# A change to a kernel

A Trainium2 kernel in raw Bass. Each change is traced through the code before it is run; then its result is given, and at the end why.

## The inputs

From the reference program:

~~~python
D_MODEL = 2048
BATCH = 1
SEQ = 256
DEPTH = 2
ROPE_THETA = 10000.0
RMS_EPS = 1e-6
DIFF_SUBLN_EPS = 1e-5
A_HEAD_DIM = 128
A_HEADS = D_MODEL // 256
A_WIDTH = A_HEADS * A_HEAD_DIM
MOBA_BLOCK = 256
MOBA_TOPK = 3
MOBA_Q_CHUNK = 64
B_HEAD_DIM = 128
B_HEADS = D_MODEL // 512
B_WIDTH = 2 * B_HEADS * B_HEAD_DIM
DENSE_Q_BLOCK = 128
EVEN_IN = 3 * A_WIDTH + 3 * B_WIDTH
EVEN_OUT = A_WIDTH + B_WIDTH
C_HEAD_DIM = 64
C_Q_HEADS = D_MODEL // C_HEAD_DIM
C_KV_HEADS = C_Q_HEADS // 8
C_WINDOW = 128
C_Q_WIDTH = C_Q_HEADS * C_HEAD_DIM
C_KV_WIDTH = C_KV_HEADS * C_HEAD_DIM
ODD_IN = C_Q_WIDTH + 2 * C_KV_WIDTH
FFN_HIDDEN = -(-8 * D_MODEL // (3 * 256)) * 256
N_EVEN = (DEPTH + 1) // 2
N_ODD = DEPTH // 2
N_MOD = 6
kernel_name = "hybrid_moba_diff_swa_adaln_trunk"
_drawn_inputs = setup_inputs
def setup_inputs(seed: int = 0) -> dict:
    key = jax.random.key(seed)
    ks = jax.random.split(key, 17)
    def nrm(k, shape, s):
        return jax.random.normal(k, shape, jnp.float32) * s
    return {
        "x": nrm(ks[0], (BATCH, SEQ, D_MODEL), 1.0),
        "c": nrm(ks[1], (BATCH, D_MODEL), 1.0),
        "ada_w": nrm(ks[2], (DEPTH, D_MODEL, N_MOD * D_MODEL), 0.5 * D_MODEL ** -0.5),
        "ada_b": nrm(ks[3], (DEPTH, N_MOD * D_MODEL), 0.02),
        "ab_w_in": nrm(ks[4], (N_EVEN, D_MODEL, EVEN_IN), D_MODEL ** -0.5),
        "ab_w_out": nrm(ks[5], (N_EVEN, EVEN_OUT, D_MODEL), EVEN_OUT ** -0.5),
        "diff_lambda": nrm(ks[6], (N_EVEN, 4, B_HEAD_DIM), 0.1),
        "diff_subln": 1.0 + nrm(ks[7], (N_EVEN, 2 * B_HEAD_DIM), 0.02),
        "swa_w_in": nrm(ks[8], (N_ODD, D_MODEL, ODD_IN), D_MODEL ** -0.5),
        "swa_b_in": nrm(ks[9], (N_ODD, ODD_IN), 0.02),
        "swa_w_out": nrm(ks[10], (N_ODD, C_Q_WIDTH, D_MODEL), C_Q_WIDTH ** -0.5),
        "swa_b_out": nrm(ks[11], (N_ODD, D_MODEL), 0.02),
        "swa_sinks": nrm(ks[12], (N_ODD, C_Q_HEADS), 0.5),
        "ffn_w_in": nrm(ks[13], (DEPTH, D_MODEL, 2 * FFN_HIDDEN), D_MODEL ** -0.5),
        "ffn_w_out": nrm(ks[14], (DEPTH, FFN_HIDDEN, D_MODEL), FFN_HIDDEN ** -0.5),
        "final_norm": 1.0 + nrm(ks[15], (D_MODEL,), 0.02),
    }
def setup_inputs(seed=0):
    import zlib
    import numpy as np
    out = dict(_drawn_inputs(seed))
    spreads = {}
    factors = {'diff_subln': 8.0,
     'swa_b_in': 8.0,
     'swa_b_out': 8.0,
     'swa_sinks': 8.0,
     'final_norm': 2.741}
    for name, (base, spread) in spreads.items():
        noise = np.random.default_rng([zlib.crc32(name.encode()), seed]).standard_normal(out[name].shape)
        drawn = base * np.exp(spread * noise) if base else spread * noise
        out[name] = jnp.asarray(drawn.astype(out[name].dtype))
    for name, factor in factors.items():
        out[name] = (out[name] * factor).astype(out[name].dtype)
    return out
~~~

## The kernel

This version passes the check below. Parts that the changes do not touch are left out, as marked.

~~~python
# ... lines 1 to 3 stand in the diff
from concourse import mybir
ALU = mybir.AluOpType
ACT = mybir.ActivationFunctionType
F32 = mybir.dt.float32
F32R = mybir.dt.float32r
BF16 = mybir.dt.bfloat16
AX_X = mybir.AxisListType.X
ds = bass.ds
P = 128
D = 2048
SEQ = 256
TT = SEQ // P
NT = 512
KT = D // P
NB = D // NT
HID = 5632
HB = 256
ADA_COLS = 6 * D
RAW = 4
PAIRS = 4
# ... lines 24 to 31 left out
LO_CREDIT = 2 * RAW
USED_CREDIT = PAIRS
ADA_CREDIT = START_SLOTS
EVAC_CREDIT = 2
HT_CREDIT = 2
class Phase:
    def __init__(self, prev, n, blocks, pairs, ada, src=None, src0=0, evacs=None, lag=0):
        self.n, self.blocks, self.pairs, self.ada, self.lag = n, blocks, pairs, ada, lag
        self.evacs = blocks if evacs is None else evacs
        self.quads = blocks * pairs // 2
        self.src, self.src0 = src, src0
        self.quad0 = prev.quad0 + prev.n * prev.quads if prev else 0
        self.block0 = prev.block0 + prev.n * prev.evacs if prev else 0
# ... lines 45 to 49 left out
    def pair(self, i, p):
        return 2 * self.quad0 + i * (2 * self.quads) + p
# ... lines 52 to 61 left out
        last = max(u for u in range(self.quads) if u % RAW == t % RAW)
        return self.quads - last + t
    def used(self, i, b):
# ... lines 65 to 88 left out
C_PE = {0: "scores", 3: "pT01", 4: "pT23", 6: "out", 7: "yT"}
# ... lines 90 to 97 left out
AB_OUT_ORDER = [(b, p) for b in range(2) for p in range(6)] + [(b, p) for b in range(2) for p in (6, 7)] + \
               [(b, p) for b in range(2, 4) for p in range(8)]
C_OUT_ORDER = [(b, p) for b in range(4) for p in range(4)] + [(b, p) for b in range(4) for p in range(4, 8)]
# ... lines 101 to 106 left out
def kernel_program(nc, T):
# ... lines 108 to 116 left out
    AB_OUT = phase(1, 4, 8, 7, src="ab_out", lag=7)
    FFN = []
    C_KV = C_Q = C_OUT = None
    for layer in range(2):
# ... lines 121 to 129 left out
        if layer == 0:
            C_KV = phase(1, 1, 8, 0, src="swa_in")
            C_Q = phase(4, 1, 8, 0, src="swa_in", src0=4)
            C_OUT = phase(1, 4, 8, 0, src="swa_out", evacs=8)
    assert chain[-1].ada0 == 96
    with ExitStack() as ctx:
        def sb(name, shape, dt=F32):
            return ctx.enter_context(nc.sbuf_tensor(name, shape, dt))
        def sem(name):
            return ctx.enter_context(nc.semaphore(name))
# ... lines 140 to 142 left out
        hT_hi = sb("hT_hi", [P, KT, SEQ], F32R)
        hT_lo = sb("hT_lo", [P, KT, SEQ], F32R)
        raw = sb("raw", [P, RAW, 4, NT])
        w_hi = sb("w_hi", [P, PAIRS, 2, NT], F32R)
        w_lo = sb("w_lo", [P, PAIRS, 2, NT], F32R)
        ada_raw = sb("ada_raw", [P, ADA_RAW, 4, NT])
        spare = sb("spare", [P, 2048])
# ... lines 150 to 165 left out
        rstd = sb("rstd", [P, 8])
# ... lines 167 to 173 left out
        ps = ctx.enter_context(nc.psum_tensor("ps", [P, 8 * 512], F32))
        def bank(b, n=1):
            return ps[:, b * 512:(b + n) * 512]
# ... lines 177 to 189 left out
        kT_c = spare[:, :].rearrange("p (g s) -> p g s", g=8)
# ... lines 191 to 193 left out
        upd = work[:, 2048:3072].rearrange("p (t n) -> p t n", t=TT)
        bias_o = ada_raw[:, 0, 3, :]
        half_c = [ada_raw[:, 0, 1:3, :]] + [work[:, a:a + 1024].rearrange("p (t n) -> p t n", t=TT) for a in (2048, 3072, 0)]
        xn = work[:, :].rearrange("p (t n) -> p t n", t=TT)
        mod_row = mod[:, :, :, :].rearrange("p l v k -> p (l v k)")
        ada_slot = [ada_raw[:, 0, :, :].rearrange("p a n -> p (a n)"),
                    ada_raw[:, 1, :, :].rearrange("p a n -> p (a n)"), spare[:, :], gate[:, :]]
# ... lines 201 to 208 left out
        final_landed = sem("final_norm_landed")
# ... lines 210 to 214 left out
        lo_ready = sem("lo_ready")
        pair_used = sem("pair_used")
        evacuated = sem("evacuated")
        s_setup = sem("setup_done")
        s_silu_c = sem("silu_c_done")
        lam_exp = sem("lam_exp_done")
        ada_done = sem("ada_tile_done")
        mods_ready = sem("mods_ready")
        ssq_done = sem("ssq_done")
# ... lines 224 to 229 stand in the diff
        ms_half = [sem(f"mean_square_done{t}") for t in range(TT)]
        root_half = [sem(f"root_done{t}") for t in range(TT)]
        rstd_last = sem("rstd_done_last_tile")
        xn_dve = [sem(f"xn_done_dve{t}") for t in range(TT)]
        xn_act = sem("xn_done_act")
# ... lines 235 to 278 left out
        def _(sp):
# ... lines 280 to 288 left out
            def weights(ph, i, t):
                sp.wait_ge(lo_ready, LO_CREDIT + 2 * (ph.quad(i, t) - ph.raw_distance(t) + 1))
                sp.dma_start(raw[:, t % RAW, :, :].rearrange("p a n -> p (a n)"),
                             T[ph.src][ph.src0 + i * ph.quads + t]).then_inc(raw_landed[t % RAW], 16)
            def body(ph, i, first=False):
                for t in range(ph.quads):
                    weights(ph, i, t)
                    for a in ph.ada_after(t):
                        if ph is FFN[1][0][0] and first and a == 0:
                            sp.wait_ge(evacuated, EVAC_CREDIT + C_OUT.block0 + 5)
# ... lines 299 to 314 left out
            for n, ph in enumerate(chain):
                if ph is START or ph is AB0:
                    continue
                if chain[n - 1].quads % RAW:
                    sp.wait_ge(lo_ready, LO_CREDIT + 2 * ph.quad0)
                body(ph, 0, True)
                repeat(sp, 1, ph.n, lambda i: body(ph, i))
            for n in range(4):
                sp.wait_ge(xn_done, 4 + n + 1)
                half = slice(n % 2 * (D // 2), (n % 2 + 1) * (D // 2))
                sp.dma_start(T["out"][:, n // 2, half], xn[:, n // 2, half]).then_inc(out_landed, 16)
            sp.wait_ge(out_landed, 64)
        @block.gpsimd
        def _(pool):
            pool.sem_inc(lo_ready, LO_CREDIT)
            pool.sem_inc(pair_used, USED_CREDIT)
            pool.sem_inc(ada_done, ADA_CREDIT)
            pool.sem_inc(evacuated, EVAC_CREDIT)
# ... lines 333 to 339 left out
            for c in range(5):
                if c == 0:
                    pool.wait_ge(xT_done, 8)
                else:
                    pool.wait_ge(evacuated, EVAC_CREDIT + C_KV.block0 + c)
                pool.dma_start(bias_c, T["swa_b_in"][c].partition_broadcast(P)).then_inc(bias_landed, 16)
            for n in range(NB):
                if n:
                    pool.wait_ge(evacuated, EVAC_CREDIT + C_OUT.block0 + n)
                pool.dma_start(bias_o, T["swa_b_out"][n].partition_broadcast(P)).then_inc(bo_landed, 16)
            pool.wait_ge(evacuated, EVAC_CREDIT + FFN[1][0][1].block0)
            pool.dma_start(spare[:, :], T["final_norm"].partition_broadcast(P)).then_inc(final_landed, 16)
        @block.scalar
        def _(act):
            def hi(ph, i, p):
                t = p // 2
                if p % 2 == 0:
                    act.wait_ge(raw_landed[t % RAW], 16 * ph.raw_fills(i, t))
                act.wait_ge(pair_used, ph.pair(i, p) + 1)
                nc.scalar.activation(w_hi[:, p % PAIRS, :, :], raw[:, t % RAW, 2 * (p % 2):2 * (p % 2) + 2, :],
                                     ACT.Copy).then_inc(hi_ready, 1)
            def square_tile(j, t):
                return nc.scalar.activation(squared[:, t, ds(j * NT, NT)], x[:, t, ds(j * NT, NT)], ACT.Square,
                                            accum_out=squares[:, t, ds(j, 1)])
            def square(j, ready):
# ... lines 365 to 375 stand in the diff
                nc.scalar.activation(rstd[:, 3:4], ssq[:, 3:4], ACT.Sqrt).then_inc(root_half[1], 1)
                if n == 4:
                    return
                act.wait_ge(rstd_last, n)
                for c in range(2, 4):
                    nc.scalar.activation(xn[:, 1, c * NT:(c + 1) * NT], x[:, 1, c * NT:(c + 1) * NT], ACT.Copy,
                                         scale=rstd[:, 1:2]).then_inc(xn_act, 1)
            def norm_out(n, nxt):
                shift, scale = mod[:, n // 2, 3 * (n % 2), :], mod[:, n // 2, 3 * (n % 2) + 1, :]
                def modulate(c):
                    act.wait_ge(xT_done, 4 * (n - 1) + c + 1)
                    for k in range(2):
                        kt = 4 * c + k
                        o = ps[:, kt * SEQ:(kt + 1) * SEQ]
                        last = nc.scalar.activation(o, o, ACT.Identity, bias=shift[:, kt:kt + 1],
                                                    scale=scale[:, kt:kt + 1])
                    last.then_inc(mod_act, 1)
                def halve(c):
                    act.wait_ge(mod_act, 4 * (n - 1) + c + 1)
                    act.wait_ge(mod_dve, 4 * (n - 1) + c + 1)
                    nc.scalar.activation(xT_hi[:, 4 * c:4 * c + 4, :],
                                         bank(2 * c, 2).rearrange("p (k s) -> p k s", k=4), ACT.Copy).then_inc(xh_done, 1)
# ... lines 398 to 403 left out
                hi(nxt, 0, 2)
                hi(nxt, 0, 3)
# ... lines 406 to 408 left out
            def copy_qT(u):
                act.wait_ge(qT_done, u + 1)
                nc.scalar.activation(qT, bank(4, 2).rearrange("p (h s) -> p h s", h=4), ACT.Copy).then_inc(qT_copied, 1)
            def copy_kT(u):
                act.wait_ge(kT_done, u + 1)
                nc.scalar.activation(kT, bank(6, 2).rearrange("p (h s) -> p h s", h=4), ACT.Copy).then_inc(kT_copied, 1)
            def copy_v(u):
                act.wait_ge(pair_used, UNIT[u][0].used(UNIT[u][1], 2) if u else USED_CREDIT + AB0.pair(0, 22))
# ... lines 417 to 430 left out
            def copy_pT(dst, done):
                act.wait_ge(pT_done, done)
                nc.scalar.activation(dst, bank(7)[:, 0:384], ACT.Copy).then_inc(pT_act, 1)
            def sub_norm(u):
# ... lines 435 to 443 left out
                nc.scalar.activation(rstd[:, 4:8], ssq[:, 4:8], ACT.Sqrt).then_inc(sub_root, 1)
# ... lines 445 to 456 left out
            nc.scalar.activation(rstd[:, 2:4], ssq[:, 2:4], ACT.Sqrt).then_inc(root_done, 1)
            act.wait_ge(rstd_done, 1)
            def normalise(c):
                for t in range(TT):
                    last = nc.scalar.activation(xn[:, t, c * NT:(c + 1) * NT], x[:, t, c * NT:(c + 1) * NT], ACT.Copy,
                                                scale=rstd[:, t:t + 1])
                last.then_inc(xn_done, 1)
            normalise(0)
            for j in range(8):
# ... lines 466 to 470 left out
                for k in range(2):
                    kt = 2 * j + k
# ... lines 473 to 490 left out
            def ab_stage(stage, u, kind):
# ... lines 492 to 497 left out
                if stage == "norm" and kind == "B":
                    sub_norm(u)
                if stage == "hi":
                    y_hi(u, 4 * u, 4, 6)
            def ab(i, prev):
                for n in range(24):
                    if i > 1 or n:
                        hi(*UNIT[i], n)
# ... lines 506 to 518 left out
            for n in range(32):
                hi(AB_OUT, 0, n)
# ... lines 521 to 523 left out
                ab_stage(TAIL_ACT.get(n), 3, "B")
                if n in (19, 21, 29):
                    j = (19, 21, 29).index(n)
                    square(j, EVAC_CREDIT + AB_OUT.block0 + j + 1)
            def root_table():
# ... lines 529 to 537 stand in the diff
                def silu_step(ph, h0, j, b):
                    blk = ph.block0 + j
                    act.wait_ge(pair_used, USED_CREDIT + 2 * ph.quad0 + 8 * (j + 1))
                    act.wait_ge(evacuated, blk + 1)
                    nc.scalar.activation(silu[:, b, :, :],
                                         bank(2 * b, 2).rearrange("p (t n) -> p t n", t=TT)[:, :, 0:HB],
                                         ACT.Silu).then_inc(silu_done, 1)
                def hidden_hi(h0, j, b):
                    act.wait_ge(hidT_done, HT_CREDIT + h0 + j + 1)
                    nc.scalar.activation(hT_hi[:, ds(2 * j, 2), :], bank(4 + b).rearrange("p (k s) -> p k s", k=2),
                                         ACT.Copy).then_inc(hTh_done, 1)
                for s, (fin, fout) in enumerate(FFN[layer]):
                    def body(i, first=False):
                        for b in range(2):
                            for p in range(8):
                                if not (first and s == 0 and b == 0 and p < AHEAD):
                                    hi(fin, i, 8 * b + p)
                                if first and b == 0:
# ... lines 556 to 562 left out
                    def out_body(i, first=False):
                        for b in range(2):
                            for p in range(fout.pairs):
                                hi(fout, i, b * fout.pairs + p)
                                if first and b == 0:
# ... lines 568 to 571 left out
                                elif s == 2 and p == 5:
                                    square(2 * i + b - 1, EVAC_CREDIT + fout.block0 + 2 * i + b)
                    out_body(0, True)
                    repeat(act, 1, fout.n, out_body)
                    h0 += 2 * fin.n
            to_norm(1, AB_OUT, FFN[0][0][0])
# ... lines 578 to 581 left out
            def c_stages(g):
# ... lines 583 to 598 left out
                for c in range(4):
                    for half, at in ((0, 6), (1, 10)):
                        if g == 8 * (c + 1) + at:
                            act.wait_ge(qT_done, 5 + 2 * c + half)
                            nc.scalar.activation(qT[:, 2 * half:2 * half + 2, :],
                                                 bank(2).rearrange("p (h s) -> p h s", h=2), ACT.Copy).then_inc(qT_copied, 1)
# ... lines 605 to 619 left out
        def _(dve):
            tt = nc.vector.tensor_tensor
            stt = nc.vector.scalar_tensor_tensor
            def lo(ph, i, p):
                dve.wait_ge(hi_ready, ph.pair(i, p) + 1)
                tt(w_lo[:, p % PAIRS, :, :], raw[:, (p // 2) % RAW, 2 * (p % 2):2 * (p % 2) + 2, :],
                   w_hi[:, p % PAIRS, :, :].bitcast(F32), ALU.subtract).then_inc(lo_ready, 1)
            def tile(slot, q):
                nc.vector.scalar_tensor_tensor(
                    out=ada_slot[slot], in0=ada_slot[slot], scalar=1.0, in1=cond[:, :], op0=ALU.mult, op1=ALU.mult,
# ... lines 630 to 639 left out
            def with_bias(layer, vec, n):
                dve.drain()
                tt(mod[:, layer, vec:vec + n, :], mod[:, layer, vec:vec + n, :], ada_bias[:, layer, vec:vec + n, :],
                   ALU.add).then_inc(mods_ready, 1)
            def gate_row(n):
                dve.wait_ge(gate_spread, n + 1)
                nc.vector.tensor_copy(gate[:, :], bank(4, 4)).then_inc(gate_copied, 1)
                dve.drain()
            def first_norm():
                dve.wait_ge(ssq_done, 1)
                nc.vector.tensor_reduce(ssq[:, 0:2], squares[:, :, :], AX_X, ALU.add)
                dve.drain()
                nc.vector.tensor_scalar(ssq[:, 2:4], ssq[:, 0:2], 1.0 / D, RMS_EPS, ALU.mult, ALU.add).then_inc(ms_done, 1)
                dve.wait_ge(root_done, 1)
                nc.vector.reciprocal(rstd[:, 0:2], rstd[:, 2:4]).then_inc(rstd_done, 1)
                dve.drain()
            def mean_square(n, t):
                dve.wait_ge(ssq_half[t], n)
                nc.vector.tensor_reduce(ssq[:, t:t + 1], squares[:, t, :], AX_X, ALU.add)
                dve.drain()
                nc.vector.tensor_scalar(ssq[:, 2 + t:3 + t], ssq[:, t:t + 1], 1.0 / D, RMS_EPS, ALU.mult,
                                        ALU.add).then_inc(ms_half[t], 1)
            def inverse(n, t):
                dve.wait_ge(root_half[t], n)
                last = nc.vector.reciprocal(rstd[:, t:t + 1], rstd[:, 2 + t:3 + t])
                dve.drain()
                return last
# ... lines 667 to 693 stand in the diff
                    dve.wait_ge(xT_done, 4 * (n - 1) + c + 1)
                    for k in range(2, 4):
                        kt = 4 * c + k
                        o = ps[:, kt * SEQ:(kt + 1) * SEQ]
                        last = nc.vector.tensor_scalar(o, o, scale[:, kt:kt + 1], shift[:, kt:kt + 1], ALU.mult, ALU.add)
                    last.then_inc(mod_dve, 1)
                def rest(c):
                    dve.wait_ge(xh_done, 4 * (n - 1) + c + 1)
                    tt(xT_lo[:, 4 * c:4 * c + 4, :], bank(2 * c, 2).rearrange("p (k s) -> p k s", k=4),
                       xT_hi[:, 4 * c:4 * c + 4, :].bitcast(F32), ALU.subtract).then_inc(xl_done, 1)
                dve.drain()
# ... lines 705 to 709 left out
                lo(nxt, 0, 2)
                lo(nxt, 0, 3)
# ... lines 712 to 714 left out
            def rope(dst, src, table, t, heads, d):
                half = d // 2
# ... lines 717 to 719 left out
                tt(tmp[:, :, 0:half], src[:, :, half:d], sin[:, :, 0:half].broadcast_to([P, heads, half]), ALU.mult)
                tt(tmp[:, :, half:d], src[:, :, 0:half], sin[:, :, half:d].broadcast_to([P, heads, half]), ALU.mult)
                tt(dst, src, cos.broadcast_to([P, heads, d]), ALU.mult)
                dve.drain()
                last = tt(dst, dst, tmp, ALU.add)
                return last
            def ab_rope(i, b):
                if i:
                    dve.wait_ge(pair_used, UNIT[i][0].used(UNIT[i][1], b))
                else:
                    dve.wait_ge(pair_used, USED_CREDIT + AB0.pair(0, 23 + b))
                dst, slot = nat_k if b else nat, (i + b) % 2 if i else AB0_SLOT[b + 1]
                for t in range(TT):
                    last = rope(dst[:, t, :].rearrange("p (h d) -> p h d", h=4),
                                bank(2 * slot + t).rearrange("p (h d) -> p h d", h=4), rope_ab, t, 4, 128)
                    dve.drain()
                nc.vector.engine_nop().then_inc(evacuated, 1)
                nc.vector.engine_nop().then_inc(roped, 1)
            def tops(u, scale, c_at=None):
# ... lines 739 to 741 left out
                dve.drain()
                if c_at is None:
                    nc.vector.tensor_scalar(negtop[:, :, :], top[:, :, :], -scale, None, ALU.mult).then_inc(top_done, 1)
# ... lines 745 to 748 left out
                dve.drain()
                for t in range(TT):
                    tt(sinkd[:, t, :], sink, top[:, t, :], ALU.subtract)
                nc.vector.tensor_scalar(negtop[:, :, :], top[:, :, :], -1.0, None, ALU.mult).then_inc(top_done, 1)
            def recip(u, r=0, c=False):
                dve.wait_ge(probs_done, u + 1)
                if c:
                    tt(den[:, :, :], den[:, :, :], sinke[:, :, :], ALU.add)
                    dve.drain()
                nc.vector.reciprocal(rden[:, r, :, :], den[:, :, :])
                dve.drain()
            def combine(u):
# ... lines 761 to 766 left out
                dve.drain()
# ... lines 768 to 773 left out
            def copy_pT(dst, done, b):
                dve.wait_ge(pT_done, done)
                nc.vector.tensor_copy(dst, bank(b)[:, 0:384]).then_inc(pT_dve, 1)
            def y_out(u, kind, r=0):
                dve.wait_ge(o_done, u + 1)
                n, d = (4, 64) if kind == "C" else (4, 128)
                if kind == "B":
                    dve.wait_ge(sub_sq, u - 1)
                    nc.vector.tensor_scalar(ssq[:, 4:8], ssq[:, 4:8], 1.0 / 256, SUBLN_EPS, ALU.mult, ALU.add).then_inc(sub_ms, 1)
                    dve.wait_ge(sub_root, u - 1)
                    nc.vector.reciprocal(rstd[:, 4:8], rstd[:, 4:8])
                    dve.drain()
                    nc.vector.tensor_scalar(rstd[:, 4:8], rstd[:, 4:8], 1.0 - LAMBDA_INIT, None, ALU.mult)
                    dve.drain()
# ... lines 788 to 800 left out
            def y_lo(u, at, n, b):
                dve.wait_ge(yTh_done, u + 1)
                tt(hT_lo[:, ds(at, n), :], ps[:, b * 512:b * 512 + n * SEQ].rearrange("p (k s) -> p k s", k=n),
                   hT_hi[:, ds(at, n), :].bitcast(F32), ALU.subtract).then_inc(yTl_done, 1)
            def setup():
# ... lines 806 to 815 left out
                dve.drain()
                nc.vector.tensor_reduce(lam[:, 0:2], prod, AX_X, ALU.add).then_inc(s_setup, 1)
# ... lines 818 to 822 left out
            for j in range(8):
# ... lines 824 to 839 left out
                dve.drain()
                pair_mods = mod[:, 0, 0:2, 2 * j:2 * j + 2]
                tt(pair_mods, pair_mods, ada_bias[:, 0, 0:2, 2 * j:2 * j + 2], ALU.add).then_inc(mods_ready, 1)
# ... lines 843 to 859 left out
            def ab(i, prev):
                for n in range(24):
# ... lines 862 to 865 left out
                    if i == 1 and n == 3:
                        dve.wait_ge(lam_exp, 1)
                        tt(lam[:, 0:1], lam[:, 3:4], lam[:, 2:3], ALU.subtract)
                        dve.drain()
# ... lines 870 to 888 left out
            def update(j, b, used):
                dve.wait_ge(pair_used, used)
                src = bank(2 * b, 2).rearrange("p (t n) -> p t n", t=TT)
                tt(upd, src, gate[:, ds(j * NT, NT)].unsqueeze(1).broadcast_to([P, TT, NT]), ALU.mult)
                dve.drain()
                xs = x[:, :, ds(j * NT, NT)]
                tt(xs, xs, upd, ALU.add).then_inc(evacuated, 1)
# ... lines 896 to 898 left out
            for n in range(32):
                lo(AB_OUT, 0, n)
# ... lines 901 to 907 left out
                if n in (17, 19, 27):
                    j = (17, 19, 27).index(n)
                    dve.drain()
                    update(j, j % 2, USED_CREDIT + AB_OUT.pair(0, AB_OUT_DONE[j]))
# ... lines 912 to 920 stand in the diff
                def gated(ph, h0, j, b):
                    dve.wait_ge(silu_done, h0 + j + 1)
                    dve.wait_ge(hidT_done, h0 + j + 1)
                    tt(hid[:, b, :, :], bank(2 * b, 2).rearrange("p (t n) -> p t n", t=TT)[:, :, HB:2 * HB],
                       silu[:, b, :, :], ALU.mult).then_inc(evacuated, 1)
                def hidden_lo(h0, j, b):
                    dve.wait_ge(hTh_done, h0 + j + 1)
                    tt(hT_lo[:, ds(2 * j, 2), :], bank(4 + b).rearrange("p (k s) -> p k s", k=2),
                       hT_hi[:, ds(2 * j, 2), :].bitcast(F32), ALU.subtract).then_inc(hTl_done, 1)
                for s, (fin, fout) in enumerate(FFN[layer]):
                    def body(i, first=False):
                        for b in range(2):
                            for p in range(8):
                                n = 8 * b + p
                                if not (first and s == 0 and n < AHEAD):
                                    lo(fin, i, n)
                                if p == 3 and not (first and b == 0):
                                    gated(fin, h0, 2 * i + b - 1, 1 - b)
                                if p == 5 and not (first and b == 0):
                                    hidden_lo(h0, 2 * i + b - 1, 1 - b)
                                if first and s and n == 3:
                                    update(NB - 1, 1, USED_CREDIT + 2 * fin.quad0)
                                ada_behind(fin, i, n)
                    def used(j):
                        return USED_CREDIT + 2 * fout.quad0 + fout.pairs * (j + 1)
                    def out_body(i, first=False):
                        for b in range(2):
                            for p in range(fout.pairs):
                                lo(fout, i, b * fout.pairs + p)
                                if first and b == 0:
# ... lines 951 to 956 left out
                                elif p == 3:
                                    if first and s == 0:
                                        gate_row(1 + 2 * layer)
                                    update(2 * i + b - 1, 1 - b, used(2 * i + b - 1))
# ... lines 961 to 972 left out
            def biased(ph, i, c):
                dve.wait_ge(pair_used, ph.used(i, 0))
                dve.wait_ge(bias_landed, 16 * (c + 1))
                tt(q_c, bank(2 if c == 1 else 0, 2).rearrange("p (t n) -> p t n", t=TT),
                   bias_c.unsqueeze(1).broadcast_to([P, TT, NT]), ALU.add).then_inc(evacuated, 1)
                dve.drain()
            def first_half(b):
                dve.wait_ge(pair_used, USED_CREDIT + C_OUT.pair(0, 4 * b + 4))
                dve.wait_ge(bo_landed, 16 * (b + 1))
                dve.drain()
                tt(half_c[b], bank(0, 2).rearrange("p (t n) -> p t n", t=TT),
                   bias_o.unsqueeze(1).broadcast_to([P, TT, NT]), ALU.add).then_inc(evacuated, 1)
            def c_keys():
                for t in range(TT):
                    rope(k_c[:, t, :, 0, 0:64], q_c[:, t, 0:256].rearrange("p (h d) -> p h d", h=4), rope_c, t, 4, 64)
                    dve.drain()
                    nc.vector.tensor_copy(k_c[:, t, :, 1, 64:128], k_c[:, t, :, 0, 0:64])
                nc.vector.tensor_copy(v_c, q_c[:, :, 256:512]).then_inc(roped, 1)
            def c_stages(g):
# ... lines 992 to 1013 left out
                for c in range(4):
                    if g == 8 * (c + 1) + 3:
                        if c == 0:
                            dve.wait_ge(kT_done, 5)
                        for t in range(TT):
                            last = rope(nat[:, t, :].rearrange("p (h d) -> p h d", h=8),
                                        q_c[:, t, :].rearrange("p (h d) -> p h d", h=8), rope_c, t, 8, 64)
                            if t == 0:
                                dve.drain()
# ... lines 1023 to 1025 left out
            for c in range(4):
                for p in range(8):
                    lo(C_Q, c, p)
                    c_stages(8 * c + p)
            def both_halves(b):
                dve.wait_ge(pair_used, USED_CREDIT + C_OUT.pair(0, 4 * b + 20))
                h = half_c[b]
                dve.drain()
                tt(h, bank(2 * (b % 2), 2).rearrange("p (t n) -> p t n", t=TT), h, ALU.add)
                dve.drain()
                tt(h, h, gate[:, ds(b * NT, NT)].unsqueeze(1).broadcast_to([P, TT, NT]), ALU.mult)
                dve.drain()
                xs = x[:, :, ds(b * NT, NT)]
                tt(xs, xs, h, ALU.add).then_inc(evacuated, 1)
            def last_first_half():
                h, j = half_c[3], slice(3 * NT, 4 * NT)
                tt(h, h, gate[:, j].unsqueeze(1).broadcast_to([P, TT, NT]), ALU.mult)
                dve.drain()
                tt(x[:, :, j], x[:, :, j], h, ALU.add)
                dve.drain()
            for n in range(32):
                lo(C_OUT, 0, n)
                c_stages(32 + n)
                if n == 20:
                    gate_row(2)
                if n in (22, 26, 30):
                    both_halves((n - 22) // 4)
                if n == 24:
# ... lines 1054 to 1069 stand in the diff
            def tr(out, in_):
                return nc.tensor.transpose(out, in_, ident[:, :])
            def pair(ph, i, b, p, slot, hi, lo, q=None, ps0=0, ps1=None):
                q = b * ph.pairs + p if q is None else q
                ps1 = ph.pairs if ps1 is None else ps1
                pe.wait_ge(lo_ready, LO_CREDIT + ph.pair(i, q) + 1)
                for k in range(2):
                    kt = 2 * p + k
                    for t in range(TT):
                        out = bank(2 * slot + t)
                        tok = slice(t * P, (t + 1) * P)
                        mm(out, hi[:, kt, tok], w_hi[:, q % PAIRS, k, :], start=(kt == 2 * ps0), stop=False)
                        mm(out, hi[:, kt, tok], w_lo[:, q % PAIRS, k, :], start=False, stop=False)
# ... lines 1083 to 1088 stand in the diff
                    last = tr(ps[:, 4 * 512 + c * P:4 * 512 + (c + 1) * P],
# ... lines 1090 to 1096 stand in the diff
                        pe.wait_ge(xn_dve[1], 2 * (n - 1) + c + 1)
                    else:
                        pe.wait_ge(xn_act, 2 * (n - 1) + c - 1)
                    for kt in range(4 * c, 4 * c + 4):
                        last = tr(ps[:, kt * SEQ + t * P:kt * SEQ + (t + 1) * P], xn[:, t, kt * P:(kt + 1) * P])
                    if t:
                        last.then_inc(xT_done, 1)
            def first_blocks(j):
                pe.wait_ge(xn_done, j // 2 + 1)
                if j >= 2:
                    pe.wait_ge(x0l_done, j - 1)
                for k in range(2):
                    kt, at = 2 * j + k, (6 + j % 2) * 512 + k * SEQ
                    for t in range(TT):
                        last = tr(ps[:, at + t * P:at + (t + 1) * P], xn[:, t, kt * P:(kt + 1) * P])
# ... lines 1112 to 1126 left out
            def scores(q, k, prev_mask):
                for h in range(4):
                    s0 = ps[:, 6 * 512 + h * P:6 * 512 + (h + 1) * P]
                    s1 = 4 * 512 + h * SEQ
                    mm(s0, ident_b[:, :], mask_own[:, :], start=True, stop=False)
                    mm(s0, q(h)[:, 0:P], k(h)[:, 0:P], start=False, stop=True)
                    mm(ps[:, s1:s1 + SEQ], q(h)[:, P:SEQ], k(h)[:, 0:SEQ], start=True, stop=False)
                    if prev_mask:
                        mm(ps[:, s1:s1 + P], ident_b[:, :], mask_prev[:, :], start=False, stop=False)
                    last = mm(ps[:, s1 + P:s1 + SEQ], ident_b[:, :], mask_own[:, :], start=False, stop=True)
# ... lines 1137 to 1165 left out
            def ab_stage(stage, u, kind):
# ... lines 1167 to 1183 left out
                if stage == "out":
# ... lines 1185 to 1189 left out
                    outputs([probs[:, h, :] for h in range(0, 4, 2 if B else 1)],
                            lambda h, t: v_ab[:, t, d * h:d * h + d],
                            lambda h: bank(4)[:, d * h:d * h + d], lambda h: bank(5)[:, d * h:d * h + d])
                if stage == "yT":
                    y_transposes(u, y, 4, 6)
            def ab(i, prev):
                for b in range(3):
                    if b == (i > 1):
                        pe.wait_ge(v_copied, i)
                    else:
                        pe.wait_ge(evacuated, EVAC_CREDIT + (2 * i + 1 if b == 2 else 2 * i))
                    for p in range(8):
                        n = 8 * b + p
                        pair(*UNIT[i], b, p, (i + b) % 2, xT_hi, xT_lo)
# ... lines 1204 to 1208 left out
                        if n == AB_Q_AT[i]:
                            q_transposes(i)
                        if n == AB_K_AT[i]:
                            pe.wait_ge(yTl_done, i)
                            k_transposes(i)
# ... lines 1214 to 1220 stand in the diff
                    pe.wait_ge(evacuated, AB_OUT.block(0, b) + 1)
                if n == 12:
                    pe.wait_ge(yTl_done, 4)
                pair(AB_OUT, 0, b, p, b % 2, hT_hi, hT_lo, q=n)
                ab_stage(TAIL_PE.get(n), 3, "B")
                if n == 12:
# ... lines 1227 to 1238 stand in the diff
                                before(i, b, p, first)
# ... lines 1240 to 1245 stand in the diff
                h0 = 22 * layer
                for s, (fin, fout) in enumerate(FFN[layer]):
                    def hid_transposes(j, b):
                        pe.wait_ge(evacuated, EVAC_CREDIT + fin.block0 + j + 1)
                        pe.wait_ge(hTl_done, h0 + j + 1)
# ... lines 1251 to 1255 left out
                    def behind_in(i, b, p, first):
                        if p == 2 and not (first and b == 0):
                            hid_transposes(2 * i + b - 1, 1 - b)
                    def before_out(i, b, p, first):
                        if first and b == 0 and p == fout.pairs - 1:
                            pe.wait_ge(hTl_done, HT_CREDIT + h0 + 2 * fin.n)
                    def behind_out(i, b, p, first):
                        if first and b == 0:
                            if p == 2:
                                hid_transposes(2 * fin.n - 1, 1)
# ... lines 1266 to 1272 stand in the diff
            norm_blocks(2)
            blocks(C_KV, xT_hi, xT_lo, x_at=2)
            def c_key_transposes():
                pe.wait_ge(roped, 9)
                for k in range(8):
                    for t in range(TT):
                        last = tr(ps[:, 4 * 512 + k * SEQ + t * P:4 * 512 + k * SEQ + (t + 1) * P],
                                  k_c[:, t, k // 2, k % 2, :])
                last.then_inc(kT_done, 1)
            def c_stages(g, part=0):
                for w in range(C_UNITS):
                    u, c, half, stage = 4 + w, w // 2, w % 2, C_PE.get(g - c_base(w))
# ... lines 1285 to 1288 left out
                    pr = probs_c[half]
                    if stage == "scores":
                        pe.wait_ge(qT_copied, 5 + w)
                        pe.wait_ge(kT_copied, 5)
                        scores(lambda h: qT[:, 2 * half + h // 2, :], lambda h: kT_c[:, 2 * c + h % 2, :], True)
# ... lines 1294 to 1303 left out
                    if stage == "out":
# ... lines 1305 to 1307 left out
                        outputs([pr[:, h, :] for h in range(4)], lambda h, t: v_c[:, t, 64 * c:64 * c + 64],
                                lambda h: bank(3)[:, 64 * h:64 * h + 64],
                                lambda h: bank(3)[:, 256 + 64 * h:256 + 64 * h + 64])
# ... lines 1311 to 1316 left out
                for c in range(4):
                    for half, at in ((0, 2), (1, 6)):
                        if g == 8 * (c + 1) + at:
                            pe.wait_ge(roped, 10 + c)
                            if c:
                                pe.wait_ge(pT_dve, 2 * (4 + 2 * c - 2 + half))
                            for h in range(2):
                                for t in range(TT):
                                    last = tr(bank(2)[:, h * SEQ + t * P:h * SEQ + (t + 1) * P],
                                              nat[:, t, (2 * half + h) * P:(2 * half + h + 1) * P])
                            last.then_inc(qT_done, 1)
            for c in range(4):
                for p in range(8):
                    if p == 0:
                        if c:
                            c_stages(8 * c, 1)
# ... lines 1333 to 1339 stand in the diff
                if n == 16:
                    spread_gate(2, G1[1])
                if k == 0 and n != 20:
                    pe.wait_ge(evacuated, EVAC_CREDIT + C_OUT.block0 + (4 + max(b - 1, 0) if late else b))
                if b == 0:
                    pe.wait_ge(yTl_done, 5 + p)
# ... lines 1346 to 1351 stand in the diff
def quads(w, blocks):
    k = w.shape[0]
    t = w.reshape(k // 512, 4, P, blocks, NT)
    return np.ascontiguousarray(t.transpose(3, 0, 2, 1, 4)).reshape(-1, P, 4 * NT)
def rope_table(dim):
    freq = np.float32(10000.0) ** (-np.arange(0, dim, 2, dtype=np.float32) / np.float32(dim))
# ... lines 1358 to 1361 left out
def layouts(i):
# ... lines 1363 to 1365 left out
    first = ab[[order[2], order[0], order[1]]].reshape(3, 4, P, 2, 2 * NT).transpose(1, 3, 0, 2, 4).reshape(12, 2, P, 2 * NT)
    first = first.transpose(0, 2, 1, 3).reshape(12, P, 4 * NT)
    swa = quads(i["swa_w_in"][0], 5).reshape(5, 4, P, 4 * NT)
    ffn_in, ffn_out = [], []
    for w_in, w_out in zip(i["ffn_w_in"], i["ffn_w_out"]):
        pairs = w_in.reshape(D, 2, HID // HB, HB).transpose(0, 2, 1, 3).reshape(D, 2 * HID)
        ffn_in.append(quads(pairs, HID // HB))
# ... lines 1373 to 1378 left out
    ada = ada_w.reshape(2, D, 6, KT, P).transpose(0, 2, 3, 4, 1).reshape(12, KT, P, D)
    ada = np.concatenate([ada[1::-1].transpose(1, 0, 2, 3).reshape(START_TILES, P, D), ada[2:].reshape(-1, P, D)])
    ab_out = quads(i["ab_w_out"][0], NB)[[4 * b + p // 2 for b, p in AB_OUT_ORDER if p % 2 == 0]]
    return {
        "x": i["x"].reshape(SEQ, D),
        "c": i["c"].reshape(D),
        "ada": ada,
        "ada_bias": ada_b.reshape(2, 6, KT, P).transpose(3, 0, 1, 2),
        "ab_in": np.concatenate([first, ab[order[3:]].reshape(-1, P, 4 * NT)]),
        "ab_out": ab_out,
        "swa_in": swa[[4, 0, 1, 2, 3]].reshape(-1, P, 4 * NT),
        "swa_out": quads(i["swa_w_out"][0], NB)[[4 * b + p // 2 for b, p in C_OUT_ORDER if p % 2 == 0]],
# ... lines 1391 to 1415 left out
~~~

## The check

Each version is built for the chip and then run in the instruction-level simulator with its race detector on. The run must end, and the outputs must be finite and agree with the reference within bounds. A version can fail by a data race, a semaphore race, a deadlock, NaN or inf, wrong values, a read of memory that it has not written, or a refusal by the build. The simulator fills memory that was never written with NaN and refuses most reads of bytes that still belong to an earlier tile.

## Change 1, to the kernel above

~~~diff
--- before.py
+++ after.py
@@ -1,3 +1,4 @@
+import itertools
 from contextlib import ExitStack
 import numpy as np
 import concourse.bass as bass
@@ -224,6 +225,7 @@
         ms_done = sem("mean_square_done")
         root_done = sem("root_done")
         x_half = sem("x_half_updated")
+        half_used = sem("first_token_tile_done")
         rstd_done = sem("rstd_done")
         xn_done = sem("xn_done")
         ssq_half = [sem(f"ssq_done{t}") for t in range(TT)]
@@ -365,11 +367,14 @@
                 act.wait_ge(evacuated, ready)
                 for t in range(TT):
                     square_tile(j, t)
-            def norm(n, ready):
+            def norm(n, ready, nxt=None):
                 act.wait_ge(x_half, n)
                 square_tile(NB - 1, 0).then_inc(ssq_half[0], 1)
                 act.wait_ge(ms_half[0], n)
                 nc.scalar.activation(rstd[:, 2:3], ssq[:, 2:3], ACT.Sqrt).then_inc(root_half[0], 1)
+                if nxt:
+                    hi(nxt, 0, 0)
+                    hi(nxt, 0, 1)
                 act.wait_ge(evacuated, ready)
                 square_tile(NB - 1, 1).then_inc(ssq_half[1], 1)
                 act.wait_ge(ms_half[1], n)
@@ -529,9 +534,7 @@
                 nc.scalar.activation(early_root[:, :], ssq[:, 2:4], ACT.Sqrt)
             def to_norm(n, ph, nxt):
                 root_table()
-                hi(nxt, 0, 0)
-                hi(nxt, 0, 1)
-                norm(n, EVAC_CREDIT + ph.block0 + ph.n * ph.evacs)
+                norm(n, EVAC_CREDIT + ph.block0 + ph.n * ph.evacs, nxt)
                 norm_out(n, nxt)
             def ffn(layer):
                 h0 = 22 * layer
@@ -667,27 +670,42 @@
             def normalise(t, c):
                 nc.vector.tensor_scalar(xn[:, t, c * NT:(c + 1) * NT], x[:, t, c * NT:(c + 1) * NT],
                                         rstd[:, t:t + 1], None, ALU.mult).then_inc(xn_dve[t], 1)
-            def norm(n, used):
+            def norm(n, used, nxt=None):
                 j = slice((NB - 1) * NT, NB * NT)
-                dve.wait_ge(pair_used, used)
                 for t in range(TT):
+                    if t:
+                        dve.wait_ge(pair_used, used)
+                    else:
+                        dve.wait_ge(half_used, n)
                     tt(upd[:, t, :], bank(2 + t), gate[:, j], ALU.mult)
+                    dve.drain()
+                    tt(x[:, t, j], x[:, t, j], upd[:, t, :], ALU.add).then_inc((x_half, evacuated)[t], 1)
                     if t == 0:
-                        dve.drain()
-                        tt(x[:, 0, j], x[:, 0, j], upd[:, 0, :], ALU.add).then_inc(x_half, 1)
-                mean_square(n, 0)
-                tt(x[:, 1, j], x[:, 1, j], upd[:, 1, :], ALU.add).then_inc(evacuated, 1)
-                inverse(n, 0)
-                if n == 4:
-                    return
-                normalise(0, 0)
-                normalise(0, 1)
+                        mean_square(n, 0)
+                        inverse(n, 0)
+                        if nxt:
+                            for c in range(4):
+                                normalise(0, c)
+                        else:
+                            final_out(0, 0)
+                if nxt:
+                    lo(nxt, 0, 0)
+                else:
+                    final_out(0, 1)
                 mean_square(n, 1)
-                normalise(0, 2)
-                inverse(n, 1).then_inc(rstd_last, 1)
-                normalise(1, 0)
-                normalise(0, 3)
-                normalise(1, 1)
+                if nxt:
+                    inverse(n, 1).then_inc(rstd_last, 1)
+                    normalise(1, 0)
+                    normalise(1, 1)
+                    lo(nxt, 0, 1)
+                else:
+                    inverse(n, 1)
+                    final_out(1, 0)
+                    final_out(1, 1)
+            def final_out(t, h):
+                half = slice(h * (D // 2), (h + 1) * (D // 2))
+                stt(out=xn[:, t, half], in0=x[:, t, half], scalar=rstd[:, t:t + 1], in1=spare[:, half],
+                    op0=ALU.mult, op1=ALU.mult).then_inc(xn_done, 1)
             def norm_out(n, nxt):
                 shift, scale = mod[:, n // 2, 3 * (n % 2), :], mod[:, n // 2, 3 * (n % 2) + 1, :]
                 def modulate(c):
@@ -912,9 +930,7 @@
                 ada_behind(AB_OUT, 0, n)
             def to_norm(n, nxt, used, mods):
                 with_bias(*mods)
-                lo(nxt, 0, 0)
-                lo(nxt, 0, 1)
-                norm(n, used)
+                norm(n, used, nxt)
                 norm_out(n, nxt)
             def ffn(layer):
                 h0 = 22 * layer
@@ -1054,16 +1070,8 @@
                     last_first_half()
             to_norm(3, FFN[1][0][0], USED_CREDIT + C_OUT.pair(0, 32), (1, 3, 2))
             ffn(1)
+            dve.wait_ge(final_landed, 16)
             norm(4, USED_CREDIT + 2 * (chain[-1].quad0 + chain[-1].n * chain[-1].quads))
-            dve.wait_ge(final_landed, 16)
-            for n in range(4):
-                if n == 0:
-                    mean_square(4, 1)
-                if n == 2:
-                    inverse(4, 1)
-                t, half = n // 2, slice(n % 2 * (D // 2), (n % 2 + 1) * (D // 2))
-                stt(out=xn[:, t, half], in0=x[:, t, half], scalar=rstd[:, t:t + 1], in1=spare[:, half],
-                    op0=ALU.mult, op1=ALU.mult).then_inc(xn_done, 1)
         @block.tensor
         def _(pe):
             mm = nc.tensor.matmul
@@ -1083,6 +1091,22 @@
                         last = mm(out, lo[:, kt, tok], w_hi[:, q % PAIRS, k, :], start=False,
                                   stop=(kt == 2 * ps1 - 1))
                 last.then_inc(pair_used, 1)
+            def token_tiles(ph, i, b, slot, hi, lo, q0, p0, first=False):
+                for t in range(TT):
+                    out, tok = bank(2 * slot + t), slice(t * P, (t + 1) * P)
+                    for n in range(4):
+                        if t == 0:
+                            pe.wait_ge(lo_ready, LO_CREDIT + ph.pair(i, q0 + n) + 1)
+                        for k in range(2):
+                            kt = 2 * (p0 + n) + k
+                            w = (q0 + n) % PAIRS
+                            mm(out, hi[:, kt, tok], w_hi[:, w, k, :], start=first and n == k == 0, stop=False)
+                            mm(out, hi[:, kt, tok], w_lo[:, w, k, :], start=False, stop=False)
+                            last = mm(out, lo[:, kt, tok], w_hi[:, w, k, :], start=False, stop=n == 3 and k == 1)
+                        if t:
+                            last.then_inc(pair_used, 1)
+                    if t == 0:
+                        last.then_inc(half_used, 1)
             def spread_gate(n, vec):
                 pe.wait_ge(mods_ready, GATES_AT[n])
                 for c in range(KT):
@@ -1090,7 +1114,7 @@
                               mod[:, vec // 6, vec % 6, c:c + 1].broadcast_to([P, P]))
                 last.then_inc(gate_spread, 1)
             def norm_blocks(n):
-                for t, c in ((0, 0), (0, 1), (1, 0), (1, 1), (0, 2), (0, 3), (1, 2), (1, 3)):
+                for t, c in itertools.product(range(TT), range(4)):
                     if t == 0:
                         pe.wait_ge(xn_dve[0], 4 * (n - 1) + c + 1)
                     elif c < 2:
@@ -1214,7 +1238,7 @@
             ab(1, "A")
             ab(2, "A")
             ab(3, "B")
-            for n, (b, p) in enumerate(AB_OUT_ORDER):
+            for n, (b, p) in enumerate(AB_OUT_ORDER[:28]):
                 if p == 0 and b == 1:
                     pe.wait_ge(v_copied, 4)
                 elif p == 0:
@@ -1227,12 +1251,14 @@
                     spread_gate(0, G1[0])
                 if n == 14:
                     pe.wait_ge(gate_copied, 1)
+            token_tiles(AB_OUT, 0, 3, 1, hT_hi, hT_lo, 28, 4)
             norm_blocks(1)
-            def blocks(ph, hi, lo, slot=0, x_at=None, before=None, behind=None):
+            def blocks(ph, hi, lo, slot=0, x_at=None, before=None, behind=None, tiles=False):
                 def body(i, first=False):
                     for b in range(ph.blocks):
                         pe.wait_ge(evacuated, ph.block(i, b) + 1)
-                        for p in range(ph.pairs):
+                        by_tile = tiles and not first and b == ph.blocks - 1
+                        for p in range(ph.pairs - 4 * by_tile):
                             if first and b == 0 and x_at is not None and p % 2 == 0:
                                 pe.wait_ge(xl_done, 4 * (x_at - 1) + max(p // 2, slot) + 1)
                             if before:
@@ -1240,6 +1266,8 @@
                             pair(ph, i, b, p, (slot + b) % 2, hi, lo)
                             if behind:
                                 behind(i, b, p, first)
+                        if by_tile:
+                            token_tiles(ph, i, b, (slot + b) % 2, hi, lo, (b + 1) * ph.pairs - 4, ph.pairs - 4)
                 body(0, True)
                 repeat(pe, 1, ph.n, body)
             def ffn(layer, n_norm):
@@ -1266,7 +1294,7 @@
                             if s == 0 and p == fout.pairs - 1:
                                 spread_gate(1 + 2 * layer, G2[layer])
                     blocks(fin, xT_hi, xT_lo, x_at=n_norm if s == 0 else None, behind=behind_in)
-                    blocks(fout, hT_hi, hT_lo, before=before_out, behind=behind_out)
+                    blocks(fout, hT_hi, hT_lo, before=before_out, behind=behind_out, tiles=s == 2)
                     pe.wait_ge(gate_copied, 2 + 2 * layer)
                     h0 += 2 * fin.n
             ffn(0, 1)
@@ -1333,7 +1361,7 @@
                         pe.wait_ge(evacuated, C_Q.block(c, 0) + (2 if c > 1 else 1))
                     pair(C_Q, c, 0, p, c == 0, xT_hi, xT_lo)
                     c_stages(8 * c + p, 0 if c == 0 or p else 2)
-            for n, (b, p) in enumerate(C_OUT_ORDER):
+            for n, (b, p) in enumerate(C_OUT_ORDER[:28]):
                 g, k, late = 32 + n, p % 4, n >= 16
                 if k == 0:
                     c_stages(g, 1)
@@ -1346,6 +1374,8 @@
                 pair(C_OUT, 0, b, p, b % 2 if late else 0, hT_hi, hT_lo, q=n, ps0=4 * late, ps1=4 + 4 * late)
                 c_stages(g, 0 if k else 2)
             pe.wait_ge(gate_copied, 3)
+            pe.wait_ge(evacuated, EVAC_CREDIT + C_OUT.block0 + 6)
+            token_tiles(C_OUT, 0, 3, 1, hT_hi, hT_lo, 28, 4, first=True)
             norm_blocks(3)
             ffn(1, 3)
     return nc
~~~

### Trace

1. Inventory, in diff order.
 - `itertools` is imported, and the semaphore `half_used` is added.
 - ACT `norm` gains `nxt`. `hi(nxt,0,0)` and `hi(nxt,0,1)` move from before the norm to after the first Sqrt.
 - DVE `norm`: tile 0 waits on `half_used` and reads bank 2. It then runs mean square, inverse and four `normalise(0,c)`. Tile 1 waits on `pair_used` and reads bank 3. `lo(nxt,0,0)` and `lo(nxt,0,1)` move inside, and `final_out` writes `xn`.
 - DVE tail: `final_landed` is waited on earlier.
 - PE `token_tiles` runs the last four pairs of an output phase token tile by token tile.
 - `norm_blocks` goes in the order (0,0..3),(1,0..3).
 - AB_OUT, the last FFN output phase of each layer and C_OUT end in `token_tiles`.

2. Do the `token_tiles` indices match the pairs they replace?
 - AB_OUT_ORDER has 12+4+16 = 32 entries. Entries 28..31 are (3,4)..(3,7), slot 3%2 = 1, so banks 2 and 3. With q0=28 and p0=4, kt runs 8..15, and w slots are 28..31 mod 4 = 0..3.
 - `start` is False there, and pair (3,0) opened the banks at n=24.
 - C_OUT entries 28..31 are (3,4)..(3,7). The old call had ps0=4, so start fell on kt=8. `first and n == k == 0` gives kt=8 in each tile.
 - FFN: b=1 is the last block, slot 1, q0=2*pairs-4, p0=pairs-4. The earlier pairs of that block carry the start.
 - The indices are right.

3. Do the four w slots stay alive through both tile passes? `hi` waits on `pair_used >= ph.pair(i, p) + 1` against a credit of 4. The overwrite of slot 0 by `hi(nxt,0,0)` therefore needs pair 28 counted, which `if t: last.then_inc(pair_used, 1)` does only in the tile 1 pass. Closed.

4. Is there a cycle around the moved `hi` and `lo`?
 - ACT's `hi(nxt,0,0)` and `hi(nxt,0,1)` need pairs 28 and 29 used.
 - PE needs lo_ready up to pair 31, and the DVE issues those `lo` calls before `to_norm`.
 - At DVE n=30, `both_halves(2)` needs 28 pairs of C_OUT, and PE does those before `token_tiles`.
 - `lo(nxt,0,0)` needs only ACT's `hi`, which precedes ACT's wait on `evacuated`. No cycle.

5. `half_used` counts: AB_OUT gives 1, FFN 0 gives 2, C_OUT gives 3, FFN 1 gives 4. `by_tile` needs `not first`, and the four output blocks in twos leave only i=1. The waits are n=1..4. Matched.

6. Were waits lost with the trimmed loops? C_OUT n=28 waited for `EVAC_CREDIT + C_OUT.block0 + 6` (4+max(3-1,0)), and the same value is now written out. It is reached by `both_halves(1)`, which frees banks 2 and 3. The dropped stage calls fall after `yTl_done` 4 (n=12) and 12 (n=19), so every y part is already present. Closed by those waits.

7. DVE tile 0 reads bank 2 while PE writes bank 3. PSUM collisions go by bank × quadrant, and these are different banks. The read of bank 2 follows `half_used`, attached to the last tile 0 matmul, and the Trainium skill's PSUM page says an increment on the engine instruction fires at completion. Closed.

8. Bank 3 is read by `tt(upd[:, 1, :], bank(3), gate[:, j])`, after `dve.wait_ge(pair_used, used)`. What may PE write next?
 - After `token_tiles`, PE enters `norm_blocks(1)`. Its first trip (t=0, c=0) waits for `xn_dve[0]` ≥ 1 and writes kt 0..3, banks 0 and 1.
 - The second trip (0,1) waits for `xn_dve[0]` ≥ 2 and writes `ps[:, kt*256 + 0 : +128]` for kt=4..7: columns 1024, 1280, 1536 and 1792. The last two lie in bank 3 (1536..2047), at bank columns 0..127 and 256..383.
 - Who orders this after the DVE's read? In the old DVE `norm`, both `tt(upd[:, t, :], bank(2 + t), ...)` came before `normalise(0, 0)`, so `xn_dve[0]` covered the reads of banks 2 and 3.
 - In the new one, `normalise(0, c)` for c=0..3 runs inside `if t == 0:`. All four increments of `xn_dve[0]` come before the DVE reads bank 3.

9. Could another wait on PE cover it?
 - In `norm_blocks` the t=0 branch has only the `xn_dve[0]` wait.
 - Between `token_tiles(AB_OUT, ...)` and `norm_blocks(1)` there is none. After C_OUT's `token_tiles` there is none either. In the FFN only `gate_copied` stands behind, and it concerns banks 4..7 and a much earlier copy.
 - The PE wait for `evacuated` block0+6 comes before `token_tiles`, not after.
 - The DVE's `evacuated` increment for tile 1 is waited on by ACT, whose later `xn_act` gates only t=1, c≥2. `xn_dve[1]` gates only t=1, and the new trip order puts all of t=0 first.
 - So PE's transpose into bank 3 and the DVE's read of it are unordered, already at norm 1.

10. On a concrete schedule, PE finishes the tile 1 matmuls while the DVE is in its third or fourth `normalise`. PE finds `xn_dve[0]` at 2 and puts transposes over the partial sums of token tile 1 that the DVE has yet to read. If the DVE reads at the same moment, it is a same-bank PE write against a DVE read. Another schedule may give right numbers, but no semaphore forces it. Norms 2 and 3 repeat the gap; norm 4 has no transposes.

11. Remaining places.
 - `upd` is work[2048:3072], i.e. xn tile 1, while `normalise(0,c)` writes work[0:2048]. These are disjoint.
 - `final_out` goes (0,0),(0,1),(1,0),(1,1), matching SP's `4 + n + 1`. The wait for `final_landed` precedes it.
 - Where `squared` lies is left out, so its overlap with xn tile 0 is undecided.

12. Weighing: indices, counts and credits hold, and no deadlock appears. The missing order on bank 3 stands in printed lines at the first of these norms, on every schedule. Overwritten sums would be its consequence, but the race detector is expected to report the unordered pair first. Forecast: a data race on PSUM bank 3 between PE's `norm_blocks` transpose (0,1) and the DVE's tile 1 read.

Verdict before the run: it fails with a data race (chance of passing: 4 in 100).

### Result

The version failed with a data race.

~~~text
PsumBankConflict: PSUM bank conflict (core 0): DVE READ(ps) and the earlier PE WRITE(ps) both use PSUM bank 3, partitions 0-31, and nothing orders them: the earlier instruction is PE instruction #1824 and engine DVE is only synchronized with PE instructions through #1816.
Prior Instruction I-9441 :  PE Matmult out=[dt.float32@ps_set+1792:[[4096, 128], [1, 128]]] in=[dt.float32@ident_set:[[128, 128], [1, 128]], dt.float32@work_set+896:[[4096, 128], [1, 128]]] start_tensor_calc=True stop_tensor_calc=True is_transpose=True tile_size=(128, 128) tile_position=(0, 0) 
Current Instruction I-5082 : DVE TensorTensor wait:S[pair_used]>=132 out=[dt.float32@work_set+2560:[[4096, 128], [1, 512]]] in=[dt.float32@ps_set+1536:[[4096, 128], [1, 512]], dt.float32@gate_set+1536:[[2048, 128], [1, 512]]] op=AluOpType.mult 
~~~

## Trying a fix

Step 8 found this fault. The message's PE write at `ps_set+1792` is `norm_blocks` trip (0,1), kt 7; the DVE read at `ps_set+1536`, waiting for `pair_used` >= 132, is the tile 1 multiply. Only `evacuated` of that last block shows bank 3 free, at all three norms.

~~~diff
--- before.py
+++ after.py
@@ -1114,8 +1114,10 @@
                               mod[:, vec // 6, vec % 6, c:c + 1].broadcast_to([P, P]))
                 last.then_inc(gate_spread, 1)
-            def norm_blocks(n):
+            def norm_blocks(n, ph):
                 for t, c in itertools.product(range(TT), range(4)):
                     if t == 0:
                         pe.wait_ge(xn_dve[0], 4 * (n - 1) + c + 1)
+                        if c == 1:
+                            pe.wait_ge(evacuated, EVAC_CREDIT + ph.block0 + ph.n * ph.evacs)
                     elif c < 2:
                         pe.wait_ge(xn_dve[1], 2 * (n - 1) + c + 1)
@@ -1253,5 +1255,5 @@
                     pe.wait_ge(gate_copied, 1)
             token_tiles(AB_OUT, 0, 3, 1, hT_hi, hT_lo, 28, 4)
-            norm_blocks(1)
+            norm_blocks(1, AB_OUT)
             def blocks(ph, hi, lo, slot=0, x_at=None, before=None, behind=None, tiles=False):
                 def body(i, first=False):
@@ -1299,5 +1301,5 @@
                     h0 += 2 * fin.n
             ffn(0, 1)
-            norm_blocks(2)
+            norm_blocks(2, FFN[0][-1][1])
             blocks(C_KV, xT_hi, xT_lo, x_at=2)
             def c_key_transposes():
@@ -1377,5 +1379,5 @@
             pe.wait_ge(evacuated, EVAC_CREDIT + C_OUT.block0 + 6)
             token_tiles(C_OUT, 0, 3, 1, hT_hi, hT_lo, 28, 4, first=True)
-            norm_blocks(3)
+            norm_blocks(3, C_OUT)
             ffn(1, 3)
     return nc
~~~

The final `evacuated` increment follows the DVE's read of bank 3 and a drain, so trip (0,1) and everything behind it is ordered. The target is ACT's own formula: block0 plus 4, 4 and 8. The DVE reaches it without any transpose, so no cycle forms, and trip (0,0) still runs early. The remaining risk is a hidden overlap, such as the left-out place of `squared` against the earlier writes of `xn` tile 0. A pass is likely. Chance of passing: 84 in 100.

The patched version passed the check.

The pass confirms that the `evacuated` wait orders the bank 3 read before trip (0,1); the patched version was not run on a chip. The patch cures the fault. It gives up the overlap of trips (0,2) and (0,3), which write banks 4 to 7 but now queue behind (0,1). "Only `evacuated`" is false: `normalise(1, 0)` raises `xn_dve[1]` after the read too. That `FFN[0][-1][1]` is the right phase rested on left-out list building.

## Why change 1 failed

The Trainium skill's PSUM page decides the case: two engines must not touch one bank and quadrant unordered. Before the change both bank reads preceded `normalise(0, 0)`, so `xn_dve[0]` protected them. A chip can be harmed: the page reports collisions as errors with wrong data, and an early transpose overwrites the sums.

The trace in hindsight. The forecast was right. Step 8 decided the case by mapping trips to banks, and step 9 ruled out the other waits. The reported pair stands at the first norm, as step 12 expected. Step 6 infers from the `yTl_done` waits that the dropped stage calls were empty, with `TAIL_PE` and `c_base` left out; the patched version drops the same calls and passes. Step 11 left the place of `squared` open, and the pass raises no complaint there. The trace named no second fault, and none showed.

To carry over. When a read is moved later on its engine, check whether a semaphore raised by work that now precedes it was what kept the next writer off those bytes or, in PSUM, out of that bank and quadrant. Map the writer's first trips to banks or bytes to see which one needs a new wait.
